# A change to a kernel

A Trainium2 kernel in raw Bass. Each change is traced through the code before it is run; then its result is given, and at the end why.

## The inputs

From the reference program:

~~~python
D_MODEL = 1024
BATCH = 1
SEQ = 256
DEPTH = 2
EPS = 1e-6
NEG_INF = -1e30
HEAD_DIM = 64
ATT_HEADS = 8
ATT_WIDTH = ATT_HEADS * HEAD_DIM
MOBA_BLOCK = 256
MOBA_TOPK = 3
MOBA_Q_CHUNK = 32
ROPE_THETA = 10000.0
CONV_WIDTH = 256
CONV_GROUPS = 4
CONV_KERNEL = 31
GLA_HEADS = 4
GLA_DK = 64
GLA_DV = 64
GLA_KWIDTH = GLA_HEADS * GLA_DK
GLA_VWIDTH = GLA_HEADS * GLA_DV
GLA_GATE_RANK = 16
GLA_TAU = 16.0
GLA_CHUNK = 64
MIX_WIDTH = ATT_WIDTH + CONV_WIDTH + GLA_VWIDTH
IN_WIDTH = 3 * ATT_WIDTH + 2 * CONV_WIDTH + 2 * GLA_KWIDTH + 2 * GLA_VWIDTH + GLA_GATE_RANK
D_FF = 2816
FFN_RES = 0.5
N_MOD = 9
DEPTH_2 = 4
N_MIXERS = 3
MEM_LEN = 256
DA_HEADS = 8
DA_QK_DIM = 64
DA_V_DIM = 2 * DA_QK_DIM
Q_BLOCK = 128
REL_BUCKETS = 32
REL_MAX_DIST = 128
HG_EXPAND = 128
HG_HEADS = D_MODEL // HG_EXPAND
HG_V_DIM = D_MODEL // HG_HEADS
HG_CHUNK = 64
SG_CHUNK = 128
SG_GROUPS = 8
SG_WIDTH = D_MODEL
SG_GROUP_DIM = SG_WIDTH // SG_GROUPS
CA_HEADS = 4
CA_HEAD_DIM = D_MODEL // CA_HEADS
def setup_inputs(seed=0):
    out = dict(first_inputs(seed))
    for name, value in second_inputs(seed + 1).items():
        if name != "x":
            out[name + "_2"] = value
    return out
def setup_inputs(seed=0):
    import zlib
    import numpy as np
    out = dict(_drawn_inputs(seed))
    spreads = {}
    factors = {'ffn1_norm': 2.807,
     'q_norm': 8.0,
     'k_norm': 8.0,
     'conv_b': 2.83,
     'conv_norm_g': 2.887,
     'conv_norm_b': 5.801,
     'gla_gate_b': 5.476,
     'gla_out_norm': 5.093,
     'ffn2_norm': 3.195,
     'norm_cross_2': 8.0,
     'norm_mem_2': 8.0,
     'norm_final_2': 2.819,
     'da_lk1_2': 3.573,
     'da_lk2_2': 6.297,
     'da_subln_2': 3.188,
     'hg_lower_bounds_2': 5.121,
     'hg_onorm_2': 6.033,
     'sg_vnorm_2': 8.0}
    for name, (base, spread) in spreads.items():
        noise = np.random.default_rng([zlib.crc32(name.encode()), seed]).standard_normal(out[name].shape)
        drawn = base * np.exp(spread * noise) if base else spread * noise
        out[name] = __import__('jax').numpy.asarray(drawn.astype(out[name].dtype))
    for name, factor in factors.items():
        out[name] = (out[name] * factor).astype(out[name].dtype)
    return out
~~~

## The kernel

This version passes the check below. Parts that the changes do not touch are left out, as marked.

~~~python
from contextlib import ExitStack
from itertools import chain, cycle
import numpy as np
import concourse.bass as bass
from concourse import mybir
F32 = mybir.dt.float32
F32R = mybir.dt.float32r
I32 = mybir.dt.int32
ALU = mybir.AluOpType
ACT = mybir.ActivationFunctionType
AX = mybir.AxisListType
P = 128
D = 1024
KT = D // P
S = 256
ST = S // P
DEPTH1 = 2
DEPTH2 = 4
DFF = 2816
STEPS = DFF // 256
# ... lines 21 to 28 left out
ADA_BUFS = 4
CONV_K = 31
TAU = 16.0
BUCKETS = 32
# ... lines 33 to 97 left out
    def __init__(self, kind, i=None, gain=None, ready=None, bank=None, mod=None, source=None, free=None,
                 pos=None, reads=None, modnorm=None, units=None, src=None, name=None, l=None, mixer=None,
                 uses=None, ada=None, last=None, gn=None, heads=None, masked=None, pairs=None, tree=None,
                 rope=None, j=None, layer=None, n=None, h=None, early=False, late=None, add=None, defer=None, turn=None, then=None,
                 out=None):
        self.kind = kind
        self.i, self.gain, self.ready, self.bank = i, gain, ready, bank
        self.mod, self.source, self.free, self.pos = mod, source, free, pos
        self.reads, self.modnorm, self.units, self.src = reads, modnorm, units, src
        self.name, self.l, self.mixer, self.uses = name, l, mixer, uses
        self.ada, self.last, self.gn, self.heads = ada, last, gn, heads
# ... lines 109 to 119 left out
    def __init__(self, pos, slot, use, read, what, cols=256, token_major=False, bank=True, b=None):
        self.pos, self.slot, self.use, self.read, self.bank = pos, slot, use, read, bank
# ... lines 122 to 125 left out
        self.stream = []
# ... lines 127 to 129 left out
        self.stages = []
    def unit(self, src, size, what, cols=256, token_major=False, bank=True, b=None):
        s = self.slot
        b = s if b is None else b
        u = Unit(len(self.stream), s, self.uses[s], self.reads[b], what, cols, token_major, bank, b)
        self.stream.append((s, self.uses[s], src, size))
        self.uses[s] += 1
        self.reads[b] += bank
        self.slot = (s + 1) % SLOTS
        return u
# ... lines 140 to 148 left out
        first = 1 - beside[1] if beside[1] < 2 else 0
        return chain(beside, cycle((first, 1 - first)))
    def ffn(self, w_in, w_out):
        s = self.slot
        a_view = w_in.rearrange("(k p) m -> p k m", p=P)
        st = Stage(kind="ffn", uses=list(self.uses), reads=list(self.reads), pos=len(self.stream))
        st.slots = [(s + i) % SLOTS for i in range(SLOTS)]
        def ab(j):
            for half in (0, 1):
                c0 = half * DFF + 256 * j
                self.unit(a_view[:, :, c0:c0 + 256], UNIT, None)
        def out(j):
            for t in (2 * j, 2 * j + 1):
                self.unit(w_out[P * t:P * (t + 1), :], D, None, bank=False)
        ab(0)
        self.slot = s
        for j in range(1, STEPS):
            ab(j)
            out(j - 1)
        out(STEPS - 1)
        return st
def build(nc, a, out):
    ctx = ExitStack()
    with ctx:
# ... lines 173 to 197 left out
        silu_c = sb("silu_c", [P, KT])
        taps = sb("taps", [P, DEPTH1, 2, CONV_K])
        rstd = sb("rstd", [P, 2, S])
# ... lines 201 to 206 left out
        ps = ctx.enter_context(nc.psum_tensor("ps", [P, 8, 512], F32))
        line = nc.dram_tensor("bias_line", (8, 384), F32, kind="Internal").ap()
# ... lines 209 to 212 left out
        ident, ones, block = const("ident"), const("ones"), const("block")
        eps = const("eps")
# ... lines 215 to 225 left out
        norm_x = work(0, KT, S)
# ... lines 227 to 229 left out
        tok_mem, mem = work(8192, ST, D), work(10240, KT, S)
        ada_acc, ada_raw = work(3584, 4, 256), work(4608, ADA_BUFS, KT, 256)
        rows = raw[:, 3, 0:512].rearrange("p (t c) -> p t c", t=4)
        conv_rows = raw[:, 3, 512:1024].rearrange("p (l c) -> p l c", l=DEPTH1)
        bucket = raw[:, 3, 1024:1408]
        bias_line = raw[:, 3, 1408:1792]
        bias_rows, bias_cols = raw[:, 3, 1792:1824], raw[:, 3, 1824:1832]
# ... lines 237 to 274 left out
        q = {n: sem(n) for n in (
            "const_in const_rest mem_in token_in rows_first rows_in misc_in line_out bias_out aux_in "
            "rows_turned misc_turned bias_mm vec_copied tok_turned tok_copied pro_v pro_s c_ready "
# ... lines 278 to 284 stand in the diff
            "level_mm level_up level_cp tree_mm tree_out tree_hi tree_lo "
            "gla_v gla_s gla_zero gla_mm gla_cp gla_tokens gla_out gla_hi gla_lo "
            "lower_done mix_f sgu_v sgu_s sgu_mm sgu_hi sgu_lo final_x final_mm final_c out_done").split()}
        ada_landed = [sem(f"ada_landed{i}") for i in range(ADA_BUFS)]
# ... lines 289 to 309 left out
        LEAD = 5
# ... lines 311 to 317 left out
        stages = plan.stages
# ... lines 319 to 323 left out
        def norm(name, i, ready, bank, mod=None, source=None):
            st = Stage(kind="norm", i=take("norm"), gain=(name, KT * i), ready=ready, bank=bank, mod=mod,
                       source=source, free=last_use[0], pos=len(plan.stream), reads=list(plan.reads),
                       modnorm=take("modnorm", mod is not None))
            stages.append(st)
            return st
        def project(name, units, src="h", l=0):
# ... lines 331 to 334 left out
        def out_project(w, mod=None, banks=None):
# ... lines 336 to 339 left out
        def ffn(w_in, w_out, mod=None, ada=None):
            st = plan.ffn(w_in, w_out)
            st.i, st.mod, st.ada = take("ffn"), mod, ada
            b = st.slots[1]
            last_use[0] = Unit(0, b, st.uses[b] + STEPS - 1, 0, None)
            stages.append(st)
            return [(q["x_new"], 4 * st.i + p + 1) for p in range(4)]
        stages.append(Stage(kind="prologue"))
        stages.append(Stage(kind="start"))
# ... lines 349 to 355 stand in the diff
                     for n, (name, c0, i, cols) in enumerate(MIX_ORDER)]
            last_use[0] = units[-1]
            stages.append(Stage(kind="mix1", l=l, units=units, last=units[-1], gn=take("gn", 5), heads=take("heads", 8),
# ... lines 359 to 361 left out
            ready = out_project(a["mix_w_out"][l], mod=(l, 1), banks=(1, 2, 0, 3))
            mixed.out = stages[-1]
            norm("ffn2_norm", l, ready, 4, mod=(l, 2))
            ready = ffn(a["ffn2_w_in"][l], a["ffn2_w_out"][l], mod=(l, 2), ada=(32, 10 * (2,)) if l == 0 else None)
        for i in range(DEPTH2):
# ... lines 367 to 412 left out
            ready = out_project(w_out)
# ... lines 414 to 423 left out
            ready = out_project(a["ca_w_o_2"][i])
# ... lines 425 to 427 left out
            ready = ffn(a["ffn_w_gu_2"][i], a["ffn_w_down_2"][i])
            stages[-1].defer, stages[-1].late = out_stage.then.defer, out_stage.then
        norm("norm_final_2", 0, ready, 2, source="final")
        stages.append(Stage(kind="final"))
        current = None
        for st in stages:
# ... lines 434 to 437 left out
        for turn, st in enumerate(scaled_norms):
# ... lines 439 to 454 left out
            def ahead(pos, far=AHEAD):
                while at[0] < n_stream and at[0] <= pos + far:
                    s, use, _, size = plan.stream[at[0]]
                    if last.get(s, -1) >= max(pos, 0):
                        return
                    split(s, use, size)
                    last[s] = at[0]
                    at[0] += 1
# ... lines 463 to 470 left out
        def Lane_conv_s(l, k):
# ... lines 472 to 481 stand in the diff
            m = st.mixer
            if m.kind == "mix1":
# ... lines 484 to 526 left out
        def _(sp):
            sent = [0]
            def load(semaphore, dst, src):
                sp.dma_start(dst, src).then_inc(semaphore, 16)
            def stream(upto):
                while sent[0] < min(upto, n_stream):
                    s, use, src, size = plan.stream[sent[0]]
                    if use == 0 and s == 1:
                        sp.wait_ge(q["tok_turned"], 4)
                    if use == 0 and s == 3:
                        sp.wait_ge(q["line_out"], 16)
                    if use > 0:
                        sp.wait_ge(hi_done[s], use)
                    if use > 0:
                        sp.wait_ge(lo_done[s], use)
                    dst = raw[:, s, 0:size]
                    if size == D:
                        load(landed[s], dst, src)
                    else:
                        load(landed[s], dst.rearrange("p (k m) -> p k m", k=KT), src)
# ... lines 547 to 555 stand in the diff
            for st in stages:
                if st.kind == "prologue":
# ... lines 558 to 563 left out
                    load(q["token_in"], tok_x, a["x"].rearrange("o (t p) d -> p (o t) d", p=P))
                    for u in range(4, 6):
                        ada(u)
# ... lines 567 to 579 stand in the diff
                        u, per = st.ada
# ... lines 581 to 588 stand in the diff
                            if (st.i, j) == (0, 6):
                                c = a["constants"]
# ... lines 591 to 599 stand in the diff
                        sp.wait_ge(q["ffn_lo"], STEPS * (3 + st.layer) + 1)
                        sp.wait_ge(q["bias_out"], 16)
# ... lines 602 to 604 left out
                    if st.kind == "sgu":
                        sp.wait_ge(q["ffn_lo"], STEPS * 5 + 1)
                        load(q["aux_in"], s_w, a["sg_w_s_2"][0].rearrange("g t s -> t g s"))
                        load(q["aux_in"], s_bias, a["sg_b_s_2"][0].partition_broadcast(P))
                    if st.kind == "out" and st.mixer.kind == "mix1" and st.mixer.l == 0:
                        sp.wait_ge(q["line_out"], 16)
# ... lines 611 to 616 stand in the diff
                        sp.wait_ge(q["final_c"], 4 * (t + 1))
                        load(q["out_done"], o[:, t:t + 1, :], tok[:, t:t + 1, :])
                    sp.wait_ge(q["out_done"], 16 * ST)
# ... lines 620 to 634 left out
        def _(act):
# ... lines 636 to 642 left out
            def prologue(st):
                def load(semaphore, dst, src):
                    nc.scalar.dma_start(dst, src).then_inc(semaphore, 16)
# ... lines 646 to 649 left out
                f(silu_c[:, :], col("c", 0, KT), ACT.Silu).then_inc(q["c_ready"], 1)
# ... lines 651 to 655 left out
                load(q["misc_in"], bias_rows[0:8, :], a["rel_bias_2"])
                for n, name in enumerate(("da_lq1_2", "da_lk1_2", "da_lq2_2", "da_lk2_2")):
                    load(q["misc_in"], lam_in[:, n, :],
# ... lines 659 to 671 stand in the diff
                for k in range(KT):
                    act.wait_ge(q["mem_t"], k + 1)
                    f(mhi[:, k, :], mem[:, k, :], ACT.Copy).then_inc(q["mem_hi"], 1)
# ... lines 675 to 679 left out
            def start(st):
                for p in range(4):
                    act.wait_ge(q["tok_turned"], p + 1)
                    f(x[:, 2 * p:2 * p + 2, :], ps[:, 4 + p, :], ACT.Copy).then_inc(q["tok_copied"], 1)
            def log_exp_tables():
                nc.scalar.preload_act_table_set("natural_log_exp_and_others")
            def norm(st):
                i = st.i
                log_exp_tables()
# ... lines 689 to 694 stand in the diff
                        for k in (2 * p, 2 * p + 1):
                            f(fhi[:, k, :], x[:, k, :], ACT.Copy, scale=col(name, at + k)).then_inc(q["norm_hi"], 1)
                    src = x
                    f(norm_x[:, 2 * p:2 * p + 2, :], src[:, 2 * p:2 * p + 2, :], ACT.Square).then_inc(q["norm_sq"], 1)
# ... lines 699 to 703 left out
                f(rstd[:, 0, :], ps[:, st.bank, 0:S], ACT.Ln, bias=eps, scale=1.0 / D).then_inc(q["norm_ln"], 1)
                act.wait_ge(q["norm_ln"], i + 1)
                f(rstd[:, 1, :], rstd[:, 0, :], ACT.Exp, scale=-0.5).then_inc(q["norm_rs"], 1)
# ... lines 707 to 712 left out
                hi = hhi
# ... lines 714 to 722 left out
            def ffn(st):
                A, B, _, O1 = st.slots
                lo0 = STEPS * st.i
                for j in range(STEPS):
                    pa, pb, o0, o1 = ffn_pos(st, j)
                    ahead(pa)
                    if st.defer is not None:
                        act.wait_ge(read[A], st.reads[A] + j + 1)
                        f(silu_a, silu_a, ACT.Silu).then_inc(q["ffn_silu"], 1)
                    else:
                        act.wait_ge(used[A], st.uses[A] + j + 1)
                        if st.reads[B] + j > 0:
                            act.wait_ge(read[B], st.reads[B] + j)
                        f(silu_a, ps[:, A, :], ACT.Silu).then_inc(read[A], 1)
                    ahead(pb)
                    if j:
                        ahead(o1, AHEAD if j < STEPS - 1 else 2)
                    act.wait_ge(read[B], st.reads[B] + j + 1)
# ... lines 741 to 752 stand in the diff
                    if (st.i, j) == (3, 1):
                        f(lam[:, 8:12], lam[:, 4:8], ACT.Exp).then_inc(q["c_ready"], 1)
                    if (st.i, j) == (3, 5):
                        act.wait_ge(*PRO.at(0, "mx_d"))
                        f(lb[:, 8:12, :], lb[:, 4:8, :], ACT.Exp).then_inc(q["c_ready"], 1)
                ahead(ffn_pos(st, STEPS)[3] - 2, 2)
            COPIES = {
# ... lines 760 to 779 left out
            def evict(u):
# ... lines 781 to 788 left out
                func, scale, dst = COPIES[name]
# ... lines 790 to 807 left out
            def mix1(st):
# ... lines 809 to 1025 left out
            def cross(st):
                for j in range(4 + 3):
# ... lines 1028 to 1035 left out
                    if 1 <= j <= 4:
# ... lines 1037 to 1039 left out
                        f(x_pt[:, (j - 1) % 2, :], ps[:, 6, :], ACT.Copy).then_inc(q["turned"], 1)
                    if j >= 3:
                        h = j - 3
                        act.wait_ge(q["values_mm"], st.heads + h + 1)
                        if h == 0:
# ... lines 1045 to 1051 stand in the diff
                    for p in range(2):
# ... lines 1053 to 1061 left out
        def _(dve):
# ... lines 1063 to 1073 left out
            def pro(name, ins):
                ins.then_inc(q["pro_v"], 1)
                dve.wait_ge(*PRO.at(0, name))
# ... lines 1077 to 1081 left out
            def other_columns(st):
# ... lines 1083 to 1089 left out
                v.memset(bias_cols[BUCKETS:BUCKETS + 1, :], NEG)
# ... lines 1091 to 1097 stand in the diff
                v.tensor_reduce(lam[:, 4:6], rows2(lam_in[:, 0, :]), AX.X, ALU.add)
                pro("lam_s", v.tensor_reduce(lam[:, 6:8], rows2(lam_in[:, 2, :]), AX.X, ALU.add))
# ... lines 1100 to 1108 stand in the diff
            t3 = float(turn - t1 - t2)
            magic = 1.5 * 2 ** 23
            def angles():
                pro("pos", v.tensor_copy(angle, pos_i))
# ... lines 1113 to 1167 left out
            def ada_pair(u, s=0):
                for c in range(2):
                    dve.wait_ge(ada_landed[(u + c) % ADA_BUFS], 16 * ((u + c) // ADA_BUFS + 1))
                if reduced[s]:
                    dve.wait_ge(q["ada_red"], reduced[s])
                reduced[s] = u + 2
                for k in range(KT):
                    for c in range(2):
                        w, acc = ada_raw[:, (u + c) % ADA_BUFS, k, :], ada_acc[:, 2 * s + c, :]
                        if k == 0:
                            m = ts(acc, w, silu_c[:, 0:1], None, ALU.mult)
                        else:
                            dve.wait_ge(q["ada_sum"], summed(u) + 2 * k + c - 1)
                            m = stt(acc, w, silu_c[:, k:k + 1], acc, ALU.mult, ALU.add)
                        m.then_inc(q["ada_sum"], 1)
            def ada_columns(u0, u1, batch, bank):
                dve.wait_ge(q["ada_red"], u1)
                for l in range(DEPTH1):
                    a0, a1 = max(2 * u0, 72 * l), min(2 * u1, 72 * (l + 1))
                    if a0 < a1:
                        m = tt(mods[:, a0:a1], ps[:, bank, a0:a1], col(f"ada_b{l}", a0 - 72 * l, a1 - a0), ALU.add)
# ... lines 1189 to 1195 stand in the diff
                    dve.wait_ge(q["norm_sq"], 4 * st.i + p + 1)
# ... lines 1197 to 1200 left out
            def low_of_x(st, p):
                name, at = st.gain
                for k in (2 * p, 2 * p + 1):
                    dve.wait_ge(q["norm_hi"], 8 * st.i + k + 1)
                    stt(flo[:, k, :], x[:, k, :], col(name, at + k), fhi[:, k, :].bitcast(F32), ALU.mult, ALU.subtract)\
                        .then_inc(q["norm_lo"], 1)
            def norm(st):
# ... lines 1208 to 1226 left out
                hi, lo = hhi, hlo
                def low(k):
# ... lines 1229 to 1232 left out
                    dve.wait_ge(q["norm_hi"], 8 * i + k + 1)
                    stt(lo[:, k, :], norm_x[:, k, :], shift, hi[:, k, :].bitcast(F32), ALU.add, ALU.subtract)\
                        .then_inc(q["norm_lo"], 1)
                src = x
                for k in range(KT):
                    g = gain[:, k:k + 1] if st.mod is not None else col(name, at + k)
                    stt(norm_x[:, k, :], src[:, k, :], g, rstd[:, 1, :], ALU.mult, ALU.mult).then_inc(q["norm_t"], 1)
                    if k and st.source != "final":
                        low(k - 1)
# ... lines 1242 to 1249 stand in the diff
                A, B, _, O1 = st.slots
                for j in range(STEPS):
                    pa, pb, o0, o1 = ffn_pos(st, j)
                    ahead(pb if st.defer is None else pa)
                    if st.defer is not None:
# ... lines 1255 to 1258 left out
                        if st.reads[B] + j > 0:
                            dve.wait_ge(read[B], st.reads[B] + j)
# ... lines 1261 to 1265 left out
                        dve.wait_ge(used[B], st.uses[B] + j + 1)
                        if lo0 + j > 0:
                            dve.wait_ge(q["ffn_lo"], lo0 + j)
                        dve.wait_ge(q["ffn_sr"], n + 1)
                        tt(product, rows2(ps[:, B, :]), silu_a, ALU.mult).then_inc(read[B], 1)
                        ahead(o1 if j else pb + 1, AHEAD if j < STEPS - 1 else 2)
                        dve.wait_ge(q["ffn_hi"], lo0 + j + 1)
                        dve.wait_ge(read[B], st.reads[B] + j + 1)
                        hi, lo = gate_parts(j)
                        tt(lo, product, hi.bitcast(F32), ALU.subtract).then_inc(q["ffn_lo"], 1)
                        continue
                    dve.wait_ge(read[A], st.reads[A] + j + 1)
                    dve.wait_ge(used[B], st.uses[B] + j + 1)
# ... lines 1279 to 1289 stand in the diff
                    if (st.i, j) == (0, 2):
# ... lines 1291 to 1301 left out
                    if (st.i, j) == (0, 8):
# ... lines 1303 to 1309 stand in the diff
                    if (st.i, j) == (3, 2):
# ... lines 1311 to 1314 left out
                        lower_bounds()
# ... lines 1316 to 1322 stand in the diff
                    if 4 * st.i > 0:
                        dve.wait_ge(q["x_new"], 4 * st.i)
                    ts(scale_out[:, :], mods[:, c:c + 8], 0.5, None, ALU.mult).then_inc(q["ffn_scale"], 1)
                    dve.wait_ge(q["ffn_scale"], st.i + 1)
                for p in range(4):
                    if p < 3:
                        dve.wait_ge(q["ffn_out"], 3 * st.i + p + 1)
                    else:
                        dve.wait_ge(used[B], st.uses[B] + STEPS + 1)
                    if st.mod:
                        for t in range(2):
# ... lines 1334 to 1339 stand in the diff
                ahead(ffn_pos(st, STEPS)[3] - 2, 2)
            def outp(st):
                for n, u in enumerate(st.units):
# ... lines 1343 to 1346 left out
                    if st.mod:
                        l, k3 = st.mod
                        for t in range(2):
                            k = 2 * n + t
# ... lines 1351 to 1363 stand in the diff
            }
# ... lines 1365 to 1388 left out
            def up(tree, L, Q, K, F):
# ... lines 1390 to 1394 left out
                elif L > 1:
# ... lines 1396 to 1399 left out
                    first = fv[:, :, 0, 0:1].broadcast_to([P, n, m])
# ... lines 1401 to 1425 left out
            def mix1(st):
# ... lines 1427 to 1810 left out
        def _(pe):
            mm = nc.tensor.matmul
# ... lines 1813 to 1825 left out
            def h_parts(src):
                return (mhi, mlo) if src == "mem" else (hhi, hlo)
# ... lines 1828 to 1835 stand in the diff
                                   skip_group_check=True)
                return o
            def unit(u, src, h, extra=()):
                weights(u)
                if u.read > 0:
                    pe.wait_ge(read[u.b], u.read)
                for e in extra:
                    pe.wait_ge(*e)
                if src == "mem":
                    pe.wait_ge(q["mem_lo"], 8)
                xh, xl = h_parts(src)
                th, tl = tiles(u.slot, u.cols)
                if src == "h" and not u.token_major and u.cols == 2 * P:
                    both(u.b, th, tl, h).then_inc(used[u.slot], 1)
                    return
                for m in range(u.cols // P if not u.token_major else ST):
                    for k in range(KT):
                        if src == "h" and h is not None and m == 0:
                            pe.wait_ge(q["norm_lo"], 8 * h + k + 1)
                        c = slice(P * m, P * m + P)
                        dst = ps[:, u.b, 256 * m:256 * m + 256]
                        if u.token_major:
                            first, last = k == 0, k == KT - 1
                            mm(dst, xh[:, k, c], th[:, k, :], start=first, stop=False)
                            mm(dst, xh[:, k, c], tl[:, k, :], start=False, stop=False)
                            o = mm(dst, xl[:, k, c], th[:, k, :], start=False, stop=last)
                        else:
                            o = product(dst, (th[:, k, c], tl[:, k, c]), xh[:, k, :], xl[:, k, :], k == 0, k == KT - 1)
                o.then_inc(used[u.slot], 1)
            def ada_pair(u, s, bank):
                pe.wait_ge(q["ada_sum"], summed(u + 2))
                for c in range(2):
                    for t in range(2):
                        at = 2 * (u + c) + t
# ... lines 1870 to 1883 stand in the diff
                        at = 256 * kk + P * t
                        k = 2 * p + kk
                        o = turn(ps[:, bank, at:at + P], tok[:, t, P * k:P * k + P])
# ... lines 1887 to 1900 stand in the diff
                pe.wait_ge(q["rows_first"], 16 * len(FIRST_ROWS))
                turn(ps[:, 0, 0:VEC_COLS[0]], rows[0:VEC_COLS[0], 0, :]).then_inc(q["rows_turned"], 1)
                pe.wait_ge(q["token_in"], 16)
                for p in range(4):
# ... lines 1905 to 1911 stand in the diff
                for t in range(1, 4):
# ... lines 1913 to 1917 left out
                turn(ps[0:BUCKETS, 1, 128:136], bias_rows[0:8, :]).then_inc(q["misc_turned"], 1)
            def start(st):
                pass
            def norm(st, late=False):
# ... lines 1922 to 1926 left out
                if st.add is not None:
                    pe.wait_ge(q["norm_add"], 3 * st.add + 3)
# ... lines 1929 to 1944 stand in the diff
                lo0 = STEPS * st.i
# ... lines 1946 to 1948 left out
                def ab(slot, n, first=False):
# ... lines 1950 to 1952 left out
                    th, tl = tiles(slot)
                    hi, lo = (hhi, hlo) if st.defer is None else (fhi, flo)
                    if first:
                        both(slot, th, tl, st.h, (hi, lo)).then_inc(used[slot], 1)
                        return
                    for m in range(2):
                        for k in range(KT):
                            c = slice(P * m, P * m + P)
                            o = product(ps[:, slot, 256 * m:256 * m + 256], (th[:, k, c], tl[:, k, c]), hi[:, k, :],
                                        lo[:, k, :], k == 0, k == KT - 1)
# ... lines 1963 to 1968 stand in the diff
                            w = (whi[:, slot, P * m:P * m + P], wlo[:, slot, P * m:P * m + P])
# ... lines 1970 to 1982 left out
                u0, per = st.ada or (0, 10 * (0,))
                apart = 4 if st.i == 3 else 2
                for n in range(apart):
# ... lines 1986 to 1995 stand in the diff
                    if st.ada:
                        ada_pair(u0 + per[0] + per[1] - 4 + 2 * n, 0, O1)
                pe.wait_ge(q["ffn_lo"], lo0 + STEPS)
# ... lines 1999 to 2001 left out
                for m in range(KT):
                    dst = ps[:, 4 + m // 2, 256 * (m % 2):256 * (m % 2) + 256]
                    for t, slot in enumerate((A, B)):
# ... lines 2005 to 2008 left out
                        if m == KT - 1:
# ... lines 2010 to 2017 stand in the diff
                    if n == 0 and st.late:
                        norm(st.late, True)
            def group_sum(g, bank, src, what):
                pe.wait_ge(q["gn_sq"], g + 1)
                mm(ps[:, bank, :], what, src, start=True, stop=True).then_inc(q["gn_ss"], 1)
# ... lines 2023 to 2039 left out
            def mix1(st):
# ... lines 2041 to 2121 left out
                def out(n, *ks):
                    u = outs[n]
                    if ks[0] == ORDER[0]:
                        weights(u)
                        if u.read > 0:
                            pe.wait_ge(read[u.b], u.read)
                    th, tl = tiles(u.slot)
                    bank = out_bank(st.out, n)
                    for k in ks:
                        pe.wait_ge(*mixer_tile(st.out, k))
                        for i, (w, x_) in enumerate(((th, fhi), (th, flo), (tl, fhi))):
                            for m in range(2):
                                o = mm(ps[:, bank, 256 * m:256 * m + 256], w[:, k, P * m:P * m + P], x_[:, k, :],
                                       start=k == ORDER[0] and i == 0 and m == 0,
                                       stop=k == ORDER[-1] and i == 2 and m == 1, skip_group_check=True)
# ... lines 2137 to 2143 stand in the diff
                half(us[4], "h", 0)
# ... lines 2145 to 2209 left out
                out(1, 3)
# ... lines 2211 to 2219 stand in the diff
                    pe.wait_ge(q["turned"], J)
# ... lines 2221 to 2223 left out
            def half(u, src, m):
# ... lines 2225 to 2231 left out
                th, tl = tiles(u.slot, u.cols)
                c = slice(P * m, P * m + P)
                dst = ps[:, u.b, 256 * m:256 * m + 256]
                for k in range(KT):
                    first, last = k == 0, k == KT - 1
# ... lines 2237 to 2439 left out
~~~

## The check

Each version is built for the chip and then run in the instruction-level simulator with its race detector on. The run must end, and the outputs must be finite and agree with the reference within bounds. A version can fail by a data race, a semaphore race, a deadlock, NaN or inf, wrong values, a read of memory that it has not written, or a refusal by the build. The simulator fills memory that was never written with NaN and refuses most reads of bytes that still belong to an earlier tile.

## Change 1, to the kernel above

~~~diff
--- before.py
+++ after.py
@@ -278,7 +278,7 @@
             "mem_turned mem_copied mem_sq mem_add mem_ss mem_ln mem_rs mem_t mem_hi mem_lo "
             "ada_sum ada_red ada_col "
             "ffn_out ffn_silu ffn_sr norm_sq norm_add norm_ss norm_ln norm_rs norm_gain norm_t norm_hi norm_lo "
-            "ffn_hi ffn_lo ffn_scale x_new "
+            "ffn_hi ffn_lo ffn_scale x_new x_half sq_half "
             "gn_sq gn_ss gn_ln gn_rs gn_out rope_mm rope_cos rope_done "
             "gate_mm gate_s gate_v taps_v conv_mm conv_v conv_s conv_hi conv_lo "
             "scores_mm masked maxed exped scaled probs turned_mm turned values_mm values_hi values_lo "
@@ -349,7 +349,7 @@
         ready = [(q["tok_copied"], p + 1) for p in range(4)]
         for l in range(DEPTH1):
             norm("ffn1_norm", l, ready, 2, mod=(l, 0))
-            ready = ffn(a["ffn1_w_in"][l], a["ffn1_w_out"][l], mod=(l, 0), ada=((8, (4,) + 10 * (2,)), (52, 10 * (2,)))[l])
+            ready = ffn(a["ffn1_w_in"][l], a["ffn1_w_out"][l], mod=(l, 0), ada=((8, (4, 4) + 8 * (2,)), (52, 10 * (2,)))[l])
             norm("mix_norm", l, ready, 2, mod=(l, 1))
             w = a["mix_w_in"][l]
             units = [plan.column(w, c0, name, i, n % 3, token_major=name in ("mv", "c_v"), cols=cols, bank=name not in ("mq", "mk"))
@@ -472,10 +472,9 @@
             return q["conv_s"], 4 * l + k
         def tree_base(n):
             return n
-        ADA_BY_PE = (4, 6)
         def summed(u):
-            return 8 * (u if isinstance(u, int) and u <= ADA_BY_PE[0] else u - ADA_BY_PE[1] + ADA_BY_PE[0])
-        MEM_BANKS = [st for st in stages if st.kind == "ffn"][3].slots[2:]
+            return 8 * u
+        MEM_BANKS = (3, 5, 7, [st for st in stages if st.kind == "ffn"][3].slots[2])
         SG_V = SG_T = 4
         MIX_F = (0, 20)
         def mixer_tile(st, k):
@@ -547,9 +546,7 @@
                     sent[0] += 1
             def ada(u):
                 l, w = divmod(u, ADA_UNITS)
-                if ADA_BUFS + ADA_BY_PE[0] <= u < ADA_BUFS + ADA_BY_PE[1]:
-                    sp.wait_ge(q["ada_red"], u - ADA_BUFS + 1)
-                elif u >= ADA_BUFS:
+                if u >= ADA_BUFS:
                     sp.wait_ge(q["ada_sum"], summed(2 * ((u - ADA_BUFS) // 2) + 2))
                 view = a["ada_w"][l].rearrange("(k p) m -> p k m", p=P)
                 load(ada_landed[u % ADA_BUFS], ada_raw[:, u % ADA_BUFS], view[:, :, 256 * w:256 * (w + 1)])
@@ -567,13 +564,15 @@
                     stream(1)
                     for u in range(6, 8):
                         ada(u)
-                    stream(3)
+                    stream(2)
                     for u in range(8, 10):
                         ada(u)
+                    stream(3)
+                    for u in range(10, 12):
+                        ada(u)
+                    stream(5)
                     sp.wait_ge(*PRO.at(0, "line"))
                     load(q["line_out"], line, bias_line[0:8, :])
-                    for u in range(10, 12):
-                        ada(u)
                 elif st.kind == "ffn":
                     stream(st.pos + 2)
                     if st.ada:
@@ -581,8 +580,8 @@
                         stream(st.pos + 2 + 4)
                         if st.i:
                             sp.wait_ge(q["norm_lo"], 8 * (st.h + 1))
-                        for j in range(len(per)):
-                            stream(st.pos + 2 + 4 * (j + 1) if j < STEPS - 1 else st.pos + 4 * STEPS)
+                        for j in range(STEPS - 1):
+                            stream(st.pos + 2 + 4 * (j + 1))
                             for n in range(per[j] if st.i or j else 0):
                                 ada(u + n)
                             u += per[j]
@@ -591,9 +590,6 @@
                                 load(q["const_rest"], con[:, N_FIRST:], c[:, N_FIRST:N_RESIDENT])
                                 sp.wait_ge(q["pro_s"], 1)
                                 load(q["const_rest"], gate_w[112:128, :, :], a["gla_gate_w"].rearrange("l r c -> r l c"))
-                    if st.i == 3:
-                        sp.wait_ge(q["norm_lo"], 8 * (st.h + 1))
-                        load(q["mem_in"], tok_mem, a["mem_2"].rearrange("o (t p) d -> p (o t) d", p=P))
                     stream(st.pos + 2 + 4 * (STEPS - 1) + 2)
                 elif st.kind in ("project", "mix1", "hgrn", "out", "diff", "sgu"):
                     if st.kind == "diff":
@@ -611,6 +607,9 @@
                         load(q["bias_out"], scratch.rearrange("r h c -> r (h c)"),
                              line.rearrange("(o h) c -> o (h c)", o=1).broadcast_to([P, 8 * 384]))
                     stream(st.units[-1].pos + 1)
+                    if st.kind == "out" and st.mixer.kind == "mix1" and st.mixer.l == 1:
+                        sp.wait_ge(q["gla_lo"], 2)
+                        load(q["mem_in"], tok_mem, a["mem_2"].rearrange("o (t p) d -> p (o t) d", p=P))
                 elif st.kind == "final":
                     o = out.rearrange("o (t p) d -> p (o t) d", p=P)
                     for t in range(ST):
@@ -659,13 +658,13 @@
                          a[name].partition_broadcast(P).rearrange("p a b -> p (a b)"))
             def mem_tiles(p):
                 act.wait_ge(q["mem_turned"], p + 1)
-                f(mem[:, 2 * p:2 * p + 2, :], ps[:, MEM_BANKS[p % 2], :], ACT.Copy).then_inc(q["mem_copied"], 1)
+                f(mem[:, 2 * p:2 * p + 2, :], ps[:, MEM_BANKS[p], :], ACT.Copy).then_inc(q["mem_copied"], 1)
                 act.wait_ge(q["mem_copied"], p + 1)
                 f(norm_x[:, 2 * p:2 * p + 2, :], mem[:, 2 * p:2 * p + 2, :], ACT.Square).then_inc(q["mem_sq"], 1)
             def mem_root():
                 log_exp_tables()
                 act.wait_ge(q["mem_ss"], 1)
-                f(rstd[:, 0, :], ps[:, MEM_BANKS[0], 0:S], ACT.Ln, bias=eps, scale=1.0 / D).then_inc(q["mem_ln"], 1)
+                f(rstd[:, 0, :], ps[:, MEM_BANKS[3], 0:S], ACT.Ln, bias=eps, scale=1.0 / D).then_inc(q["mem_ln"], 1)
                 act.wait_ge(q["mem_ln"], 1)
                 f(rstd[:, 1, :], rstd[:, 0, :], ACT.Exp, scale=-0.5).then_inc(q["mem_rs"], 1)
             def mem_high():
@@ -689,6 +688,12 @@
                 if i > 0:
                     act.wait_ge(q["norm_lo"], 8 * i)
                 for p in range(4):
+                    if p == 3 and st.modnorm and st.mod:
+                        act.wait_ge(q["x_half"], st.modnorm)
+                        f(norm_x[:, 6, :], x[:, 6, :], ACT.Square).then_inc(q["sq_half"], 1)
+                        act.wait_ge(*st.ready[p])
+                        f(norm_x[:, 7, :], x[:, 7, :], ACT.Square).then_inc(q["norm_sq"], 1)
+                        continue
                     act.wait_ge(*st.ready[p])
                     if st.defer is not None:
                         name, at = st.gain
@@ -741,12 +746,14 @@
                     if j < STEPS - 1 and st.uses[O1] + j > 0:
                         act.wait_ge(used[O1], st.uses[O1] + j)
                     f(gate_parts(j)[0], product, ACT.Copy).then_inc(q["ffn_hi"], 1)
-                    if (st.i, j) == (0, 10):
+                    if (st.i, j) == (0, 9):
                         rope_tables()
-                    if st.i == 3 and j in (1, 2):
-                        mem_tiles(2 * j - 2)
-                        mem_tiles(2 * j - 1)
-                    if (st.i, j) == (3, 4):
+                    if (st.i, j) == (3, 0):
+                        for p in range(3):
+                            mem_tiles(p)
+                    if (st.i, j) == (3, 2):
+                        mem_tiles(3)
+                    if (st.i, j) == (3, 5):
                         mem_root()
                     if (st.i, j) == (3, 7):
                         mem_high()
@@ -1045,7 +1052,7 @@
                             act.wait_ge(used[st.last.slot], st.last.use + 1)
                         f(hhi[:, 2 * h:2 * h + 2, :], ps[:, (7, 3)[h % 2], :], ACT.Copy).then_inc(q["values_hi"], 1)
             def outp(st):
-                for u in st.units[:2] if st.mixer.kind == "mix1" else st.units:
+                for u in st.units[:3] if st.mixer.kind == "mix1" else st.units:
                     ahead(u.pos)
             def final(st):
                 for t in range(ST):
@@ -1091,7 +1098,7 @@
                 pro("cols", v.tensor_copy(bias_cols[0:BUCKETS, :], ps[0:BUCKETS, 1, 128:136]))
             def bias_and_lambda():
                 dve.wait_ge(q["misc_turned"], 2)
-                pro("line", v.tensor_copy(bias_line[0:8, :], ps[0:8, 0, 0:384]))
+                pro("line", v.tensor_copy(bias_line[0:8, :], ps[0:8, 7, 0:384]))
                 pro("cols_s", ts(lam[:, 14:16], col("q_norm", 0, 2), 0.125, None, ALU.mult))
                 tt(lam_in[:, 0, :], lam_in[:, 0, :], lam_in[:, 1, :], ALU.mult)
                 pro("lam_m", tt(lam_in[:, 2, :], lam_in[:, 2, :], lam_in[:, 3, :], ALU.mult))
@@ -1100,9 +1107,9 @@
             def prologue(st):
                 first_columns(st)
                 ada_pair(2, 1)
+                ada_pair(4, 0)
+                ahead(-1, 1)
                 other_columns(st)
-                ahead(-1, 1)
-                bias_and_lambda()
             turn = 2 * np.pi
             t1 = 6.28125
             t2 = float(np.float32(np.round((turn - t1) * 2 ** 22) / 2 ** 22))
@@ -1189,7 +1196,7 @@
                 m.then_inc(q["ada_col"], 1)
                 dve.wait_ge(q["ada_col"], batch)
             def start(st):
-                ada_pair(6, 0)
+                ada_pair(6, 1)
                 ada_columns(0, 8, 1, 3)
             def add_up(st):
                 for p in range(1, 4 if st.add is not None else 1):
@@ -1242,8 +1249,6 @@
                 if st.source == "final":
                     return
                 low(KT - 1)
-                if st.mod == (0, 1):
-                    ada_columns(30, 32, 3, 1)
                 ahead(st.pos)
             def ffn(st):
                 lo0 = STEPS * st.i
@@ -1279,11 +1284,13 @@
                     if lo0 + j > 0:
                         dve.wait_ge(q["ffn_lo"], lo0 + j)
                     tt(product, silu_a, rows2(ps[:, B, :]), ALU.mult).then_inc(read[B], 1)
+                    if (st.i, j) == (0, 0):
+                        bias_and_lambda()
                     ahead(o1 if j else pb + 1, AHEAD if j < STEPS - 1 else 2)
                     dve.wait_ge(q["ffn_hi"], lo0 + j + 1)
                     hi, lo = gate_parts(j)
                     tt(lo, product, hi.bitcast(F32), ALU.subtract).then_inc(q["ffn_lo"], 1)
-                    if st.ada and j < len(st.ada[1]):
+                    if st.ada and j < STEPS - 1:
                         u0, per = st.ada
                         for n in range(per[j] // 2):
                             ada_pair(u0 + sum(per[:j]) + 2 * n, n)
@@ -1303,7 +1310,7 @@
                         bounded("cos", turned_cos, 0.25)
                     if (st.i, j) == (3, 3):
                         mem_added()
-                    if (st.i, j) == (3, 5):
+                    if (st.i, j) == (3, 6):
                         mem_scaled()
                     if (st.i, j) == (3, 8):
                         mem_low()
@@ -1316,7 +1323,7 @@
                 ahead(ffn_pos(st, STEPS)[3] - 2, 1)
                 if st.ada:
                     u0, per = st.ada
-                    ada_columns(u0, u0 + sum(per[:STEPS - 1]), 2 if st.i == 0 else st.i + 3, O1)
+                    ada_columns(u0, u0 + sum(per), st.i + 2, O1)
                 if st.mod:
                     l, n = st.mod
                     c = 72 * l + 8 * (3 * n + 2)
@@ -1334,6 +1341,8 @@
                             k = 2 * p + t
                             m = stt(x[:, k, :], ps[:, 4 + p, 256 * t:256 * t + 256], scale_out[:, k:k + 1], x[:, k, :],
                                     ALU.mult, ALU.add)
+                            if k == 6:
+                                m.then_inc(q["x_half"], 1)
                     else:
                         m = tt(x[:, 2 * p:2 * p + 2, :], x[:, 2 * p:2 * p + 2, :], rows2(ps[:, 4 + p, :]), ALU.add)
                     m.then_inc(q["x_new"], 1)
@@ -1351,13 +1360,17 @@
                             c = 72 * l + 8 * (3 * k3 + 2) + k
                             m = stt(x[:, k, :], ps[:, bank, 256 * t:256 * t + 256], mods[:, c:c + 1], x[:, k, :],
                                     ALU.mult, ALU.add)
+                            if k == 6:
+                                m.then_inc(q["x_half"], 1)
                     else:
                         m = tt(x[:, 2 * n:2 * n + 2, :], x[:, 2 * n:2 * n + 2, :], rows2(ps[:, bank, :]), ALU.add)
                     m.then_inc(read[u.b], 1)
                     if st.then and n:
                         low_of_x(st.then, n - 1)
+                    if st.mixer.kind == "mix1" and n == 0:
+                        ahead(st.units[1].pos)
                 if st.mixer.kind == "mix1":
-                    ahead(st.units[1].pos)
+                    ahead(st.units[2].pos)
             COPIES = {
                 "dv": lambda i: dv[:, :, 256 * i:256 * i + 256],
                 "xv": lambda i: xv[:, :, 256 * i:256 * i + 256],
@@ -1828,8 +1841,10 @@
             def both(slot, th, tl, h, src=(hhi, hlo)):
                 hi, lo = src
                 for k in range(KT):
-                    pe.wait_ge(q["norm_lo"], 8 * h + k + 1)
-                    for i, (w, x_) in enumerate(((th, hi), (th, lo), (tl, hi))):
+                    pe.wait_ge(q["norm_hi"], 8 * h + k + 1)
+                    for i, (w, x_) in enumerate(((th, hi), (tl, hi), (th, lo))):
+                        if i == 2:
+                            pe.wait_ge(q["norm_lo"], 8 * h + k + 1)
                         for m in range(2):
                             o = mm(ps[:, slot, 256 * m:256 * m + 256], w[:, k, P * m:P * m + P], x_[:, k, :],
                                    start=k == 0 and i == 0 and m == 0, stop=k == KT - 1 and i == 2 and m == 1,
@@ -1870,14 +1885,6 @@
                         dst = ps[:, bank, at:at + 1] if isinstance(u, int) else ps[:, bank, bass.ds(at, 1)]
                         o = mm(dst, ada_acc[:, 2 * s + c, P * t:P * t + P], ones[:, 0:1], start=True, stop=True)
                 o.then_inc(q["ada_red"], 2)
-            def ada_direct(u, bank):
-                pe.wait_ge(ada_landed[u % ADA_BUFS], 16 * (u // ADA_BUFS + 1))
-                for t in range(2):
-                    dst = ps[:, bank, 2 * u + t:2 * u + t + 1]
-                    for k in range(KT):
-                        o = mm(dst, ada_raw[:, u % ADA_BUFS, k, P * t:P * t + P], silu_c[:, k:k + 1], start=k == 0,
-                               stop=k == KT - 1)
-                o.then_inc(q["ada_red"], 1)
             def turn_tiles(tok, p, bank):
                 for kk in range(2):
                     for t in range(ST):
@@ -1887,14 +1894,12 @@
                 return o
             def mem_turn(p):
                 pe.wait_ge(q["mem_in"], 16)
-                if p > 1:
-                    pe.wait_ge(q["mem_copied"], p - 1)
-                turn_tiles(tok_mem, p, MEM_BANKS[p % 2]).then_inc(q["mem_turned"], 1)
+                turn_tiles(tok_mem, p, MEM_BANKS[p]).then_inc(q["mem_turned"], 1)
             def mem_sum():
                 pe.wait_ge(q["mem_copied"], 4)
                 pe.wait_ge(q["mem_add"], 3)
                 for k in range(2):
-                    o = mm(ps[:, MEM_BANKS[0], 0:S], ones, norm_x[:, k, :], start=k == 0, stop=k == 1)
+                    o = mm(ps[:, MEM_BANKS[3], 0:S], ones, norm_x[:, k, :], start=k == 0, stop=k == 1)
                 o.then_inc(q["mem_ss"], 1)
             def prologue(st):
                 pe.wait_ge(q["const_in"], 16)
@@ -1905,7 +1910,7 @@
                     turn_tiles(tok_x, p, 4 + p).then_inc(q["tok_turned"], 1)
                 ada_pair(0, 0, 3)
                 ada_pair(2, 1, 3)
-                ada_direct(4, 3)
+            def late_rows():
                 n_rows = sum(2 if r in ("q_norm", "k_norm", "gla_out_norm") else 1 for r in ROWS) - len(FIRST_ROWS)
                 pe.wait_ge(q["rows_in"], 16 * n_rows)
                 pe.wait_ge(*PRO.at(0, "vec"))
@@ -1929,16 +1934,26 @@
                     for k in range(2):
                         o = mm(ps[:, st.bank, 0:S], ones, norm_x[:, k, :], start=k == 0, stop=k == 1)
                 for p in range(4 if st.add is None else 0):
-                    pe.wait_ge(q["norm_sq"], 4 * st.i + p + 1)
+                    halves = p == 3 and st.mod and st.modnorm
+                    if not halves:
+                        pe.wait_ge(q["norm_sq"], 4 * st.i + p + 1)
                     for k in (2 * p, 2 * p + 1):
+                        if halves and k == 6:
+                            pe.wait_ge(q["sq_half"], st.modnorm)
+                        if halves and k == 7:
+                            pe.wait_ge(q["norm_sq"], 4 * st.i + p + 1)
                         o = mm(ps[:, st.bank, 0:S], ones, norm_x[:, k, :], start=k == 0, stop=k == KT - 1)
                 o.then_inc(q["norm_ss"], 1)
                 if st.mod == (0, 0):
+                    late_rows()
+                    ada_pair(4, 0, 3)
                     pe.wait_ge(*PRO.at(0, "cols"))
-                    mm(ps[0:8, 0, 0:384], bias_cols[0:BUCKETS + 1, :], bucket[0:BUCKETS + 1, :], start=True,
+                    mm(ps[0:8, 7, 0:384], bias_cols[0:BUCKETS + 1, :], bucket[0:BUCKETS + 1, :], start=True,
                        stop=True).then_inc(q["misc_turned"], 1)
-                    ada_direct(5, 3)
-                    ada_pair(6, 0, 3)
+                    ada_pair(6, 1, 3)
+                if st.mod == (1, 2):
+                    for p in range(3):
+                        mem_turn(p)
             def ffn(st):
                 U, R = st.uses, st.reads
                 A, B, O0, O1 = st.slots
@@ -1963,6 +1978,8 @@
                     o.then_inc(used[slot], 1)
                 def outs(n, first=False):
                     pe.wait_ge(q["ffn_lo"], n + (lo0 + 1))
+                    if first and st.i == 3:
+                        pe.wait_ge(q["mem_copied"], 3)
                     for t, slot in enumerate((O0, O1)):
                         weights_of(slot, n)
                         for m in range(KT):
@@ -1986,10 +2003,9 @@
                     step(n, n == 0)
                     for c in range(per[n] // 2):
                         ada_pair(u0 + sum(per[:n]) + 2 * c, c, O1)
-                    if st.i == 3 and n in (0, 1):
-                        mem_turn(2 * n)
-                        mem_turn(2 * n + 1)
-                    if st.i == 3 and n == 2:
+                    if st.i == 3 and n == 0:
+                        mem_turn(3)
+                    if st.i == 3 and n == 3:
                         mem_sum()
                 with pe.Fori(apart, STEPS - 1) as n:
                     step(n)
@@ -2010,8 +2026,6 @@
                             o.then_inc(used[slot], 1)
                     if m in (1, 3, 5):
                         o.then_inc(q["ffn_out"], 1)
-                if len(per) == STEPS:
-                    ada_pair(u0 + sum(per[:-1]), 0, B)
             def project(st):
                 for n, u in enumerate(st.units):
                     unit(u, st.src, st.h, st.free if n == 0 else ())
@@ -2137,7 +2151,7 @@
                     if ks[-1] == ORDER[-1]:
                         o.then_inc(used[u.slot], 1)
                 for n in range(3):
-                    unit(us[n], "h", st.h, ((q["ada_col"], 3),) if n == 1 and l == 0 else ())
+                    unit(us[n], "h", st.h)
                 half(us[3], "h", 0)
                 gates()
                 half(us[3], "h", 1)
@@ -2211,9 +2225,7 @@
                 out(3, 0, 1, 2, 3)
                 out(2, 0, 1, 2, 3)
                 for n in range(4):
-                    out(n, 6, 7)
-                for n in range(4):
-                    out(n, 4, 5)
+                    out(n, 6, 7, 4, 5)
             def turn_probs(J, parts, at):
                 pe.wait_ge(q["probs"], J + 1)
                 if J > 0:
~~~

### Trace

1. The hunks in order.
- Semaphores: adds `x_half` and `sq_half`.
- Plan: ada counts of the first ffn become (4, 4) plus eight 2s.
- `summed` becomes 8*u. `MEM_BANKS` becomes (3, 5, 7, slots[2]).
- SP: `ada` has one wait form. The prologue order moves the `line` load behind `stream(5)`. The ffn loop covers ten steps. The `mem_in` load moves to the out stage of mix layer 1, behind `gla_lo` >= 2.
- ACT: new mem banks, a split square for x tiles 6 and 7, rope tables at j=9, mem work at j=0, 2, 5, and a third `ahead` in `outp`.
- PE: `both` reorders its products, `ada_direct` goes, `late_rows` moves after norm 0, half waits are added, mem turns move, and the final out calls merge.

2. Ada counts. 4+4+16=24, so units 8 to 31. The next stages take 32..51 and 52..71. Python steps give 8, 10, then 12, 14. The loop uses `u0 + per[0] + per[1] - 4 + 2 * n`: n=2 gives 16 and n=9 gives 30. Other stages have per 2,2, so n=2 gives u0+4. DVE's `u0 + sum(per[:j])` gives 16 at j=2 and 30 at j=9. They agree.

3. Ada sums. Each pair increments `ada_sum` 16 times, so pair u ends at 8(u+2). SP unit 8 waits 48 (pair 4), unit 10 waits 64 (pair 6), unit 12 waits 80, unit 14 waits 96. Pairs 8 and 10 run at j=0, so both waits are met before j=1 needs the buffers.

4. Accumulators. Pair 4 on s=0 needs `ada_red` 2. Pair 6 on s=1 needs 4. Pair 8 needs 6, pair 10 needs 8, pair 12 needs 10. PE supplies 2 and 4 in the prologue, 6 and 8 after norm 0, and 10 and 12 after step 0. No accumulator is rewritten before its matmul finishes.

5. Do PE and DVE block each other at the start? DVE `other_columns` needs `late_rows`, now behind norm 0's sum. That sum needs `norm_sq` 4 from ACT, which needs only copied token tiles. The first modnorm is 0, as `take` counts from zero for `st.i`, so no `x_half` wait applies. PE then waits `cols`, which DVE reaches with `misc_turned` 1. DVE start supplies sum 64 for `ada_pair(6,1,3)`, and `ada_columns` waits 8. The chain moves forward. ACT's prologue lines are partly omitted, and none shown waits for `cols`.

6. Stream in the prologue. The plan gives positions 0:s0, 1:s1, 2:s0, 3:s1, 4:s2, 5:s3. `stream(5)` stops before position 5, the one that waits `line_out`. Position 3 needs slot 1 split, which DVE's norm does through `ahead(0)`. Position 2 is issued before the wait for 64. DVE's `ahead(pb)` at j=0 needs at most position 2. Hence `bias_and_lambda` is reached, and the line store follows. The SP order forms no cycle.

7. Bank 7 for the bias line. PE writes it after `norm_sq` 4, which follows ACT's copy out of bank 7. DVE reads it at ffn (0,0) before the first `ffn_lo`. `outs(0)` waits `ffn_lo` 1 before writing banks 4..7. `pro` waits the copy's completion. Banks 0 and 1 are free after the `cols` wait. The bank is closed on both sides. `pro_v` order is kept, since no `pro` call is shown in start or norm. Where `lam_in` lies is left out.

8. Batches of `ada_col`. Start is 1, then i+2 gives 2, 3, 4. Units 8..31 are now all read at ffn 0's end, so the norm's columns and mix1's wait for 3 have nothing left to order. The consumers of `mods` are DVE instructions after the batch wait, and ACT's norm bias, which waits `norm_t` from DVE.

9. Halves. DVE increments `x_half` once for k=6 in each mod ffn and out. Norms with modnorm 1..5 wait 1..5, matching ffn, out, ffn, ffn, out. `sq_half` reaches the same values. `norm_sq` still rises once at p=3. PE waits `sq_half` for k=6 and `norm_sq` for k=7. The `continue` skips no shown instruction needed for p=3.

10. `both`. `norm_hi` 8h+k+1 covers the hi tile, and the lo product is now third and waits `norm_lo`. Start stays at i=0, m=0, and stop at i=2. The group sums the same three products. In deferred stages `norm_hi` k=0 waits `st.ready[0]`, so the x update has landed, and the bank's own read waits are not removed.

11. Memory banks. Does bank 3 clash with A or B of ffn 3? Projection width 3088 gives twelve 256-column units and a narrower one that holds the last 16 columns; with four out units that is 17. Ffns end two slots later, so starts run 0, 3, 1, 0. Ffn 3 then has slots 0, 1, 2, 3, and the banks are 3, 5, 7, 2, clear of A and B. `MIX_ORDER` is omitted, but the distinct fourth bank fits this count.

12. Memory order. Three turns follow norm (1,2)'s sum, when `norm_sq` shows the earlier reads of bank 3 done. ACT copies them at j=0, and `outs` first waits `mem_copied` 3 before touching 5 and 7. Turn 3 goes to bank 2 at n=0 and is copied at j=2. `mem_added` is at j=3, and `mem_sum` at n=3 lies within apart=4. Then root j=5, scaled j=6, high j=7, low j=8, each after its producer. ACT's squares overwrite `norm_x` only after `used` showed all `norm_lo`. No wait runs backwards.

13. The `mem_in` load. It writes work 8192..10239 once `gla_lo` reaches 2 and no longer waits for `norm_lo`. Does layer 1's mixer still use those bytes? The `gla_lo` increments and work map are left out. If each layer increments once, 2 means layer 1's last GLA write. Nothing printed shows a conflict.

14. Out calls. Each unit's last call still ends in tile 5, which was last before, so stop and `used` fire once. The four units' banks differ between the unit being written and the one being read. DVE's early `ahead(units[1].pos)` needs unit 0 used, already waited for, and ACT's rounding of the unit it splits. `units[2]` needs unit 1. PE's out calls depend on neither.

15. Rope tables at j=9 follow the DVE block at j=8. The SP loop's dropped eleventh trip is covered by `stream(st.pos+44)`.

16. Counts, banks and waits close in every printed place. The riskiest access is the early `mem_in` DMA, ordered by `gla_lo` >= 2 alone, and next the bank 3/5/7 turns, closed by `mem_copied` 3. The forecast is a pass, with the hidden work map as the remaining doubt.

Verdict before the run: it passes the check (chance of passing: 73 in 100).

### Result

The version passed the check. It also gave the right result on a Trainium2 chip.

## Why change 1 passed

A near version deadlocked:

~~~text
DeadlockException: Deadlock detected!
simulate(): machine quiescent with 45 timeline(s) still parked — deadlock:
  core 0 I-13656: parked on SemWait { wait: SyncWait { sync_type: semaphore, id: 155, ant_name: Some("norm_sq"), wait_mode: sem_ge_imm, wait_value: Some(13), wait_reg: None }, receive_overhead_ns: 29 }
  core 0 I-1764: parked on SemWait { wait: SyncWait { sync_type: semaphore, id: 205, ant_name: Some("gla_v"), wait_mode: sem_ge_imm, wait_value: Some(22), wait_reg: None }, receive_overhead_ns: 35 }
[cut]
~~~

From that version to this one:

~~~diff
--- before.py
+++ after.py
@@ -607,8 +607,8 @@
                         load(q["bias_out"], scratch.rearrange("r h c -> r (h c)"),
                              line.rearrange("(o h) c -> o (h c)", o=1).broadcast_to([P, 8 * 384]))
+                    stream(st.units[-1].pos + 1)
                     if st.kind == "out" and st.mixer.kind == "mix1" and st.mixer.l == 1:
                         sp.wait_ge(q["gla_lo"], 2)
                         load(q["mem_in"], tok_mem, a["mem_2"].rearrange("o (t p) d -> p (o t) d", p=P))
-                    stream(st.units[-1].pos + 1)
                 elif st.kind == "final":
                     o = out.rearrange("o (t p) d -> p (o t) d", p=P)
@@ -1324,5 +1324,5 @@
                 if st.ada:
                     u0, per = st.ada
-                    ada_columns(u0, u0 + sum(per), 2 if st.i == 0 else st.i + 3, O1)
+                    ada_columns(u0, u0 + sum(per), st.i + 2, O1)
                 if st.mod:
                     l, n = st.mod
~~~

It could most easily have broken in the renumbered `ada_col` batches. `ada_columns` increments `ada_col` once and then runs `dve.wait_ge(q["ada_col"], batch)`, so each batch must equal the number of calls so far. The change removes `ada_columns(30, 32, 3, 1)`. The calls left are start (1) and ffn 0, 1 and 2, and `st.i + 2` gives 2, 3 and 4.

The near version kept `2 if st.i == 0 else st.i + 3`. At ffn 1 the count is 3 while the wait asks for 4, and only Vector's own later calls could raise it. Vector stops before ffn 1 issues its x updates. Norm 3 therefore never gets its `st.ready`, and its first `norm_sq` value is 4*3+0+1 = 13, the value in the message. The message does not show the `ada_col` wait, so the root is derived from the code. The instruction parked on 13 is likely TensorE's. The wait on `gla_v` 22 is likely secondary; its lines are left out.

The near version also put the `gla_lo` wait and `mem_in` load before the out stage's stream. That branch belongs to layer 1's out stage, which this stall precedes; that order alone is not run. The deciding rule comes from the code: a wait above all increments that can still arrive never ends.

The trace in hindsight. The forecast was right. Step 8 decided it: "Start is 1, then i+2 gives 2, 3, 4" recounts correctly against the four remaining calls. Step 13 rests on left-out `gla_lo` increments and the work map, and examines only the bytes, not whether the queued wait could hold back weights. Steps 11 and 14 rest on the omitted `MIX_ORDER` and `ORDER`, step 5 partly on the omitted `take` and ACT prologue. The passing run settles these doubts for this version, and the separate chip run gave the right result too. Neither run shows what the earlier placement of the `mem_in` wait would do by itself.

To carry over. When a change removes one increment from a numbered semaphore series, recount every later wait value against the increments issued up to that point, above all where the waiting engine is the one that increments.
